# A change to a kernel

A Trainium2 kernel in Tile. Each change is traced through the code before it is run; then its result is given, and at the end why.

## The inputs

From the reference program:

~~~python
D_MODEL = 1024
BATCH = 1
SEQ = 512
DEPTH = 2
GRID_W = 64
CTX_LEN = 256
HEAD_DIM = 64
N_Q_HEADS = 8
N_KV_HEADS = 2
ATTN_WIDTH = N_Q_HEADS * HEAD_DIM
KV_WIDTH = 2 * N_KV_HEADS * HEAD_DIM
CONV_CH = D_MODEL - ATTN_WIDTH
CONF_K = 31
ROPE_AXIS_DIM = HEAD_DIM // 2
ROPE_THETA = 10000.0
Q_BLOCK = 128
EVEN_IN = ATTN_WIDTH + KV_WIDTH + 2 * CONV_CH
SC_K = 3
N_EXPERTS = 16
EC_CAPACITY = 2
EXPERT_FF = 1024
N_MOD = 6
EPS = 1e-6
N_EVEN = (DEPTH + 1) // 2
N_ODD = DEPTH // 2
kernel_name = "hybrid_attn_conformer_shortconv_ec_moe_dit"
_drawn_inputs = setup_inputs
def setup_inputs(seed: int = 0) -> dict:
    key = jax.random.key(seed)
    ks = iter(jax.random.split(key, 32))
    def nrm(shape, s):
        return jax.random.normal(next(ks), shape, jnp.float32) * s
    def gain(shape):
        return 1.0 + nrm(shape, 0.1)
    L, D, E, F = DEPTH, D_MODEL, N_EXPERTS, EXPERT_FF
    return {
        "x": nrm((BATCH, SEQ, D), 1.0),
        "c": nrm((BATCH, D), 1.0),
        "ctx": nrm((BATCH, CTX_LEN, D), 1.0),
        "c_ctx": nrm((D,), 1.0),
        "ada_w": nrm((L, D, N_MOD * D), 0.5 * D ** -0.5),
        "ada_b": nrm((L, N_MOD * D), 0.1),
        "norm1_g": gain((L, D)),
        "norm2_g": gain((L, D)),
        "ev_w_in": nrm((N_EVEN, D, EVEN_IN), D ** -0.5),
        "ev_q_g": gain((N_EVEN, HEAD_DIM)),
        "ev_k_g": gain((N_EVEN, HEAD_DIM)),
        "ev_conv_w": nrm((N_EVEN, CONF_K, CONV_CH), CONF_K ** -0.5),
        "ev_conv_b": nrm((N_EVEN, CONV_CH), 0.02),
        "ev_ln_g": gain((N_EVEN, CONV_CH)),
        "ev_ln_b": nrm((N_EVEN, CONV_CH), 0.02),
        "ev_w_out": nrm((N_EVEN, ATTN_WIDTH + CONV_CH, D), (ATTN_WIDTH + CONV_CH) ** -0.5),
        "sc_w_in": nrm((N_ODD, D, 3 * D), D ** -0.5),
        "sc_conv_w": nrm((N_ODD, SC_K, D), SC_K ** -0.5),
        "sc_w_out": nrm((N_ODD, D, D), D ** -0.5),
        "moe_w_r": nrm((L, D, E), D ** -0.5),
        "moe_w_gate": nrm((L, E, D, F), D ** -0.5),
        "moe_w_up": nrm((L, E, D, F), D ** -0.5),
        "moe_w_down": nrm((L, E, F, D), F ** -0.5),
        "final_g": gain((D,)),
    }
def setup_inputs(seed=0):
    import zlib
    import numpy as np
    out = dict(_drawn_inputs(seed))
    spreads = {}
    factors = {'ctx': 5.438,
     'ev_q_g': 8.0,
     'ev_k_g': 8.0,
     'ev_conv_b': 8.0,
     'ev_ln_g': 2.944,
     'ev_ln_b': 8.0}
    for name, (base, spread) in spreads.items():
        noise = np.random.default_rng([zlib.crc32(name.encode()), seed]).standard_normal(out[name].shape)
        drawn = base * np.exp(spread * noise) if base else spread * noise
        out[name] = jnp.asarray(drawn.astype(out[name].dtype))
    for name, factor in factors.items():
        out[name] = (out[name] * factor).astype(out[name].dtype)
    return out
~~~

## The kernel

This version passes the check below. Parts that the changes do not touch are left out, as marked.

~~~python
from contextlib import ExitStack
import concourse.bass as bass
import concourse.tile as tile
from concourse import mybir
from concourse.masks import make_identity
from concourse._compat import with_exitstack
F32 = mybir.dt.float32
BF16 = mybir.dt.bfloat16
F32R = mybir.dt.float32r
I32 = mybir.dt.int32
U32 = mybir.dt.uint32
AF = mybir.ActivationFunctionType
OP = mybir.AluOpType
AX = mybir.AxisListType
D = 1024
S = 512
KD = D // 128
NT = S // 128
NCTX = 2
NE = 16
EPS = 1e-6
TAPS = 31
GATE = (1, 3, 9, 13)
SCHED = {"order": (
    "sp1 fl0 sp2 Lkv cx fl1 fl2 sp3 u1 cf0 cf1 cf2 Lq0 rt tp0.0 tp0.1 tp0.2 tp0.3 tp0.4 tp0.5 fl3 sp4 u2 "
    "u3 fl4 cf3 cf4 cf5 tp0.6 sp5 tp0.7 tp0.8 Lu1 tp0.9 tp0.10 tp0.11 tp0.12 tp0.13 tp0.14 sp6 fl5 cf7 "
    "cf6 u4 Lg1 tp0.15 tp1.0 sp7 u5 ks kp kr0 tp1.1 tp1.2 tp1.3 tp1.4 fl6 sp8 u6 Lq1 tp1.5 tp1.6 tp1.7 "
    "tp1.8 tp1.9 fl7 tp1.10 kr1 sp9 u7 kh0 kh1 kh2 qs0 qp00 qp01 tp1.11 tp1.12 tp1.13 tp1.14 fl8 fl9 sp10 "
    "kf1 qp03 u8 tp1.15 kh4 kh5 kf0 kf2 kh3 qh00 qh01 qp02 sp11 u9 fl10 kf3 kf4 kf5 qf00 tp2.0 tp2.1 "
    "tp2.2 tp2.3 sp12 u10 qf01 qh02 sc000 rd000 tp2.4 sp13 qh03 tp2.5 tp2.6 fl11 tp2.7 qf02 u11 qf03 "
    "sc001 rd001 sc002 rd002 qs1 tp2.8 fl12 sc003 u12 rd003 sc010 rd010 sc011 rd011 qp10 qp11 tp2.9 "
    "tp2.10 qh10 u13 fl13 qh11 sc012 rd012 sc013 rd013 mn0 mr0 qp12 tp2.11 tp2.12 tp2.13 sc100 rd100 st0 "
    "ex0 st1 ex1 sc101 rd101 sc102 rd102 sc103 rd103 sc110 qp13 rd110 st2 sc111 rd111 pv0 qf10 qf11 st3 "
    "ex2 ad1 st4 tp2.14 tp2.15 qh12 ex3 sc112 rd112 qh13 tp3.0 tp3.1 pv1 pv2 ad2 qf12 fl14 fl15 ex4 sc113 "
    "tp3.2 rd113 ad3 pv3 qf13 st5 ex5 mn1 mr1 sc200 rd200 pv4 st6 ex6 ad4 pv5 ad5 tp3.3 sc201 rd201 sc202 "
    "rd202 st7 ex7 sc203 fl16 fl17 rd203 sc210 rd210 sc211 rd211 tp3.4 pv6 tp3.5 tp3.6 fl18 st8 ex8 sm0 "
    "ad7 fl19 tp3.7 st9 ex9 no0 sc212 rd212 st10 ad8 fl20 ex10 sc213 ad9 tp3.8 fl21 st11 ex11 rd213 mn2 "
    "sc300 rd300 pv7 pv8 pv9 pv10 mr2 st12 st13 st14 ad10 ex12 pv11 ad11 tp3.9 tp3.10 tp3.11 tp3.12 "
    "tp3.13 tp3.14 tp3.15 ln0 ex13 sc301 rd301 sc302 rd302 sc303 rd303 sc310 rd310 sc311 rd311 ln1 ex14 "
    "sm1 pv12 ln2 pv13 no1 ad13 st15 st16 ex15 sc312 rd312 pv14 ad14 ln3 ex16 sc313 rd313 pv15 ad15 ln4 "
    "st17 ex17 mn3 mr3 pv16 ad16 ln5 st18 ex18 g2 pv17 ad17 st19 ex19 rs lw0 lw1 pv18 ws0 st20 ln6 ws1 "
    "ex20 sm2 pv19 pv20 ad19 ln7 ln8 st21 ex21 no2 ad20 st22 ex22 ad21 ln9 ln10 ln11 st23 pv21 pv22 ad22 "
    "ex23 lt0 lt1 lt2 pv23 ad23 fl22 fl23 lt3 "
).split()}
@with_exitstack
def backbone(ctx, tc, x, c, cx, c_ctx, ada_w, ada_b, norm1_g, norm2_g, ev_w_in, ev_q_g, ev_k_g,
             ev_conv_w, ev_conv_b, ev_ln_g, ev_ln_b, ev_w_out, sc_w_in, sc_conv_w, sc_w_out,
             moe_w_r, moe_w_gate, moe_w_up, moe_w_down, final_g, rope_cos, rope_sin, out):
    nc = tc.nc
    pe, act, dve, pool = nc.tensor, nc.scalar, nc.vector, nc.gpsimd
    ctx.enter_context(tc.manual_schedule())
    keep = ctx.enter_context(tc.tile_pool(name="keep", bufs=1))
    ringp = ctx.enter_context(tc.tile_pool(name="ringp", bufs=5))
    bigp = ctx.enter_context(tc.tile_pool(name="bigp", bufs=9))
    wp = ctx.enter_context(tc.tile_pool(name="wp", bufs=3))
    tp = ctx.enter_context(tc.tile_pool(name="tp", bufs=11))
    pp = ctx.enter_context(tc.tile_pool(name="pp", bufs=5))
    sp = ctx.enter_context(tc.tile_pool(name="sp", bufs=4))
    psum = ctx.enter_context(tc.tile_pool(name="psum", bufs=1, space=bass.MemoryType.PSUM))
    cnt = [0]
    def nm(p):
        cnt[0] += 1
        return f"{p}{cnt[0]}"
    def T(shape, dt=F32):
        return tp.tile(shape, dt, tag="t", name=nm("t"))
    def BIG(shape, dt=F32):
        return bigp.tile(shape, dt, tag="big", name=nm("big"))
    def W(shape, dt=F32):
        return wp.tile(shape, dt, tag="w", name=nm("w"))
    def P3(shape, dt=F32):
        return pp.tile(shape, dt, tag="p", name=nm("p"))
    def C4(shape, dt=F32):
        return tp.tile(shape, dt, tag="t", name=nm("t"))
    def RING(shape):
        return ringp.tile(shape, F32, tag="ring", name=nm("ring"))
    slots = [0]
    def SLOT(shape):
        i = slots[0]
        slots[0] += 1
        j = (i if i < 2 else i - 2 if i < 17 else i - 4) % 15
        return BIG(shape) if i in (17, 18) or j >= 8 else RING(shape) if j < 5 else W(shape)
    def PA(shape):
        return psum.tile(shape, F32, tag="pa", name=nm("pa"), bufs=2)
    def PB(shape):
        return psum.tile(shape, F32, tag="pb", name=nm("pb"), bufs=4)
    def SM(shape, dt=F32, tag="sm", bufs=14):
        return sp.tile(shape, dt, tag=tag, name=nm("sm"), bufs=bufs)
    def K(shape, name, dt=F32):
        return keep.tile(shape, dt, tag=name, name=name)
    def bcast_rows(src, n):
        return bass.AP(tensor=src.tensor, offset=src.offset, ap=[[0, 128], [1, n]])
    early = RING([128, 2048])
    used = [0]
    def EARLY(*dims):
        n = 1
        for d in dims:
            n *= d
        a = early[:, used[0]:used[0] + n]
        used[0] += n
        if len(dims) == 1:
            return a
        names = "abc"[:len(dims)]
        return a.rearrange(f"p ({' '.join(names)}) -> p {' '.join(names)}", **dict(zip(names, dims)))
# ... lines 104 to 132 left out
    make_identity(nc, ident)
    ones = K([128, 128], "ones")
    dve.memset(ones, 1.0)
    sel = K([128, 2], "sel")
    dve.memset(sel, 0.0)
# ... lines 138 to 140 left out
    iota = K([128, 128], "iota")
    pool.iota(iota, pattern=[[1, 128]], base=0, channel_multiplier=0, allow_small_or_imprecise_dtypes=True)
    pidx = K([128, 1], "pidx")
    pool.iota(pidx, pattern=[[0, 1]], base=0, channel_multiplier=1, allow_small_or_imprecise_dtypes=True)
    tri = K([128, 128], "tri", BF16)
    dve.tensor_scalar(tri, iota, pidx, None, op0=OP.is_ge)
    ones16 = K([128, 128], "ones16", BF16)
    dve.memset(ones16, 1.0)
    def vec_T(src, n, dst):
        p = PB([128, 128])
        pe.transpose(p[:, 0:n], src[0:n, :], ident[0:n, 0:n])
        dve.tensor_copy(dst, p[:, 0:n])
        return dst
# ... lines 154 to 163 left out
    def ada_finish(l, r, ps):
        st = T([128, 4, 128])
        act.copy(st, ps.rearrange("p (a b) -> p a b", b=128))
        pt = PB([128, 4, 4, 32])
        for cb in range(4):
            pe.transpose(pt[:, cb], st[:, cb, :], ident)
        for b in range(2 if l == 0 and r == 0 else 1):
            dve.tensor_tensor(
                mT[l][b][:, r * 16:(r + 1) * 16].rearrange("p (g a) -> p a g", a=4),
                pt[:, :, :, b],
                vaT[:, l * 48 + r * 16:l * 48 + (r + 1) * 16].rearrange("p (g a) -> p a g", a=4),
                op=OP.add)
    def ada_chunk(l, r, k):
        w = RING([128, 2048])
        nc.sync.dma_start(w, ada_w[l, k * 128:(k + 1) * 128, r * 2048:(r + 1) * 2048])
        return w
    def ada_vec_steps(l, rounds):
        for r in rounds:
# ... lines 182 to 193 left out
            for g in range(4):
                pe.matmul(ps[32 * g:32 * g + 32, :], ones[:, 0:32], acc[g], start=True, stop=True,
                          tile_position=(0, 32 * g))
            ada_finish(l, r, ps)
# ... lines 198 to 213 left out
    def mod_scale(l, b, g0, s0, name):
        a = K([128, KD], name)
        dve.scalar_tensor_tensor(a, mT[l][b][:, s0 * 8:s0 * 8 + 8], 1.0, vaT[:, g0:g0 + 8],
                                 op0=OP.add, op1=OP.mult)
        return a
    def diag4(col):
        dg = T([128, 4, 128])
        dve.tensor_tensor(dg, ident[:, None, :].to_broadcast([128, 4, 128]),
                          col[:, :, None].to_broadcast([128, 4, 128]), op=OP.mult)
        return dg
    def diag_rows(dg):
        p = PB([128, 512])
        pe.matmul(p, ones, dg.rearrange("p a b -> p (a b)"), start=True, stop=True)
        return p
    def row_bcast(col, dst):
        for half in range(2):
            act.copy(dst[half], diag_rows(diag4(col[:, half * 4:half * 4 + 4])))
    def gate_steps(l, G2):
        dg = [diag4(mT[l][0][:, 16 + half * 4:20 + half * 4]) for half in range(2)]
        yield
        for half in range(2):
            G2.append(C4([128, 512]))
            act.copy(G2[half], diag_rows(dg[half]))
        yield
    def router_steps(l, got):
        a2 = mod_scale(l, 0, 112 + l * 8, 4, f"a2_{l}")
        sh2 = mT[l][0][:, 24:32]
        for k in range(KD):
            pool.tensor_scalar(wra[:, k, 0:NE], wr[:, l, k], a2[:, k:k + 1], None, op0=OP.mult)
        wb = T([128, KD, NE])
        dve.tensor_tensor(wb, wr[:, l], sh2[:, :, None].to_broadcast([128, KD, NE]), op=OP.mult)
        ws = SM([128, NE])
        dve.tensor_reduce(ws, wb.rearrange("p k e -> p e k"), axis=AX.X, op=OP.add)
        yield
        pc = PB([128, NE])
        pe.matmul(pc, ones, ws, start=True, stop=True)
        cb = SM([128, NE])
        dve.tensor_copy(cb, pc)
        got += [a2, sh2, cb]
        yield
# ... lines 254 to 262 left out
        for _ in range(3):
# ... lines 264 to 268 left out
    def newton(v, ss, inv, n):
        got = []
        for _ in newton_steps(v, ss, inv, n, got):
            pass
        return got[0]
    def sum_squares(tiles):
        ss = SM([128, len(tiles)])
        for i, a in enumerate(tiles):
            junk = PA([128, D])
            act.activation(junk, a, AF.Square, accum_out=ss[:, i:i + 1])
        return ss
    def rstd_steps(ss, n, got):
        yield from newton_steps(SM([128, n], tag=f"nt{n}", bufs=4), ss, 1.0 / D, n, got)
    def halves_rstd_steps(ss, tiles, got):
        n = len(tiles)
        s2 = SM([128, n])
        ts_ = slice(tiles[0], tiles[0] + n)
        dve.tensor_tensor(s2, ss[:, 0, ts_], ss[:, 1, ts_], op=OP.add)
        yield from rstd_steps(s2, n, got)
    def diag_of(rstd, dg):
        n = rstd.shape[1]
        dve.tensor_tensor(dg[:, 0:n], ident[:, None, :].to_broadcast([128, n, 128]),
                          rstd[:, :, None].to_broadcast([128, n, 128]), op=OP.mult)
    def rstd_diag(tiles, dg):
        n = len(tiles)
        diag_of(newton(SM([128, n], tag=f"nt{n}", bufs=4), sum_squares(tiles), 1.0 / D, n), dg)
        return dg
    def split(hi, lo, src):
        act.copy(hi, src)
        pool.tensor_tensor(lo, src, hi.bitcast(F32), op=OP.subtract)
    def flip(xr, dg, n, k, p, t0=0):
        for t in range(t0, n):
            pe.matmul(p[:, t * 128:(t + 1) * 128], xr[t][:, k * 128:(k + 1) * 128], dg[:, t], start=True, stop=True)
        return p
    def modulate(src, a, sh, hi, lo, hook=None, ks=range(KD), lag=2):
        for k in ks:
            p = src(k)
            f = T([128, p.shape[1]])
            act.activation(f, p, AF.Identity, scale=a[:, k:k + 1], bias=sh[:, k:k + 1])
            dve.tensor_copy(hi(k), f)
            (pool if k % 2 else dve).tensor_tensor(lo(k), f, hi(k).bitcast(F32), op=OP.subtract)
            if hook and k >= lag:
                hook(k - lag)
        if hook:
            for k in range(KD - lag, KD):
                hook(k)
    def mm3(o, terms, first=True, last=True):
        n = len(terms)
        for i, (ah, al, bh, bl) in enumerate(terms):
            pe.matmul(o, ah, bh, start=first and i == 0, stop=False)
            pe.matmul(o, ah, bl, start=False, stop=False)
            pe.matmul(o, al, bh, start=False, stop=last and i == n - 1)
    def load_piece(src, c0, slot=None):
        w = (slot or RING)([128, KD, 256])
        nc.sync.dma_start(w, src[:, c0:c0 + 256].rearrange("(k p) n -> p k n", p=128))
        return w
    def split_cols(w, j):
        hl = W([128, 2, KD, 128], F32R)
        split(hl[:, 0], hl[:, 1], w[:, :, j * 128:(j + 1) * 128])
        return hl[:, 0], hl[:, 1]
    def split_rows(w, kh):
        hl = W([128, 2, 4, 256], F32R)
        split(hl[:, 0], hl[:, 1], w[:, kh * 4:(kh + 1) * 4, :])
        return hl[:, 0], hl[:, 1]
    def run_units(units, ahead=2, done=None):
        done = done or {}
        for i in range(min(ahead, len(units))):
            if i not in done:
                done[i] = units[i][0]()
        for i, (_, run) in enumerate(units):
            if i + ahead < len(units):
                done[i + ahead] = units[i + ahead][0]()
            run(done.pop(i))
    def chan_mm(p, w, Hh, Hl, mid=None):
        for kh in range(2):
            mm3(p, [(w[0][:, k], w[1][:, k], Hh[k], Hl[k]) for k in range(kh * 4, kh * 4 + 4)],
                first=(kh == 0), last=(kh == 1))
            if kh == 0 and mid:
                mid()
    def tok_mm(p, w, kh, Zh, Zl, n, first, last):
        for k in range(4):
            for t in range(n):
                ts_ = slice(t * 128, (t + 1) * 128)
                z = kh * 4 + k
                mm3(p[:, t], [(Zh[z][:, ts_], Zl[z][:, ts_], w[0][:, k], w[1][:, k])],
                    first=(first and k == 0 and t % 2 == 0), last=(last and k == 3 and t % 2 == 1))
    dg0 = rstd_diag(h, T([128, NT, 128]))
    xT = [BIG([128, 4, S]) for _ in range(2)]
    for i, _ in enumerate(ada_steps([(0, 0, k) for k in range(KD)], 0)):
        for k in {3: (0, 1), 4: (2, 3), 5: (4, 5), 6: (6, 7)}.get(i, ()):
            (act.copy if k % 2 else dve.tensor_copy)(xT[k // 4][:, k % 4], flip(h, dg0, NT, k, PB([128, S])))
    adas = ada_steps([(0, r, k) for r in (1, 2) for k in range(KD)] + [(1, 0, k) for k in range(KD)], 2)
    def fill(n):
        for _ in range(n):
            next(adas, None)
    a1 = mod_scale(0, 0, 96, 1, "a1_0")
    ac = mod_scale(0, 1, 96, 1, "ac_0")
    win = ev_w_in[0]
    pu0 = load_piece(win, 768, BIG)
    pg0 = load_piece(win, 1280, BIG)
    hc = BIG([128, 2, D])
    nc.sync.dma_start(hc, cx[0].rearrange("(t p) d -> p t d", p=128))
    hch = [hc[:, t] for t in range(NCTX)]
    hnh = [BIG([128, 4, S], F32R) for _ in range(2)]
    hnl = [BIG([128, 4, S], F32R) for _ in range(2)]
    Hh = [hnh[k // 4][:, k % 4] for k in range(KD)]
    Hl = [hnl[k // 4][:, k % 4] for k in range(KD)]
    raws = {"u0": pu0, "g0": pg0}
    first = {}
    def first_mm(p, w):
        def f(k):
            mm3(p, [(w[0][:, k], w[1][:, k], Hh[k], Hl[k])], first=(k == 0), last=(k == KD - 1))
        return f
# ... lines 382 to 387 left out
    MID = TAPS // 2
# ... lines 389 to 408 left out
    def E(name, after, fn):
        ev[name] = (after, fn)
# ... lines 411 to 414 left out
    for i in range(24):
        E(f"fl{i}", [f"fl{i - 1}"] if i else [], lambda: fill(1))
    qt = BIG([128, NT, 512])
    kvt = BIG([128, NT + NCTX, 256])
    ck = {}
    def load(name, c0):
        raws[name] = load_piece(win, c0)
    for i, (n_, c0) in enumerate((("kv", 512), ("q0", 0), ("u1", 1024), ("g1", 1536), ("q1", 256))):
        E(f"L{n_}", [], lambda n_=n_, c0=c0: load(n_, c0))
    def glu_units(j):
        def run_u(w):
            if j == 0:
                ck["u"] = first_p
                return
            ck["u"] = PB([128, S])
            chan_mm(ck["u"], w, Hh, Hl)
        def run_g(w):
            psg = PB([128, S])
            chan_mm(psg, w, Hh, Hl)
            sg = T([128, S])
            act.activation(sg, psg, AF.Sigmoid)
            gpads[j] = T([128, S])
            dve.tensor_tensor(gpads[j], ck["u"], sg, op=OP.mult)
        return [(lambda: split_cols(raws[f"u{j // 2}"], j % 2), run_u),
                (lambda: split_cols(raws[f"g{j // 2}"], j % 2), run_g)]
    def ctx_prep():
        ck["d"] = rstd_diag(hch, BIG([128, NCTX, 128]))
        ck["h"] = BIG([128, KD, 256], F32R)
        ck["l"] = BIG([128, KD, 256], F32R)
    def ctx_flip(k):
        modulate(lambda k: flip(hch, ck["d"], NCTX, k, PB([128, 256])), ac, mT[0][1][:, 0:8], lambda k: ck["h"][:, k], lambda k: ck["l"][:, k], ks=[k])
    E("cx", [], ctx_prep)
    for k in range(KD):
        E(f"cf{k}", ["cx"], lambda k=k: ctx_flip(k))
    def kv_unit(kh):
        def run(w):
            if kh == 0:
                ck["p"] = PA([128, NT, 256])
                ck["c"] = PA([128, NCTX, 256])
            tok_mm(ck["p"], w, kh, Hh, Hl, NT, kh == 0, kh == 1)
            tok_mm(ck["c"], w, kh, [ck["h"][:, k] for k in range(KD)], [ck["l"][:, k] for k in range(KD)], NCTX,
                   kh == 0, kh == 1)
            if kh == 1:
                act.copy(kvt[:, 0:NT], ck["p"])
                act.copy(kvt[:, NT:NT + NCTX], ck["c"])
        return (lambda: split_rows(raws["kv"], kh), run)
    def q_unit(i, kh):
        def run(w):
            if kh == 0:
                ck["p"] = PA([128, NT, 256])
            tok_mm(ck["p"], w, kh, Hh, Hl, NT, kh == 0, kh == 1)
            if kh == 1:
                act.copy(qt[:, :, i * 256:(i + 1) * 256], ck["p"])
        return (lambda: split_rows(raws[f"q{i}"], kh), run)
    rs = {}
    def head_rstd(tag, srcs, nhead):
        n = len(srcs) * nhead
        ss = SM([128, n], tag=f"ss{tag}", bufs=1)
        for t, a in enumerate(srcs):
            sq = T([128, nhead, 64])
            act.activation(sq, a.rearrange("p (a b) -> p a b", b=64), AF.Square)
            dve.tensor_reduce(ss[:, t * nhead:(t + 1) * nhead], sq, axis=AX.X, op=OP.add)
        vv = SM([128, n], tag=f"nt{tag}", bufs=1)
        rs[tag] = SM([128, n], tag=f"rs{tag}", bufs=1)
        dve.tensor_copy(rs[tag], newton(vv, ss, 1.0 / 64, n))
    def k_stats():
        head_rstd("k", [kvt[:, t, 0:128] for t in range(NT + NCTX)], 2)
    def q_stats(half):
        head_rstd(f"q{half}", [qt[:, t, half * 256:(half + 1) * 256] for t in range(NT)], 4)
    tabs = []
    def rope_tables():
        for i in range(2):
            tb = G5[:, i * 512:(i + 1) * 512].rearrange("p (a b c) -> p a b c", a=4, b=NT)
            g1 = qkg[:, i * 64:i * 64 + 32]
            g2 = qkg[:, i * 64 + 32:i * 64 + 64]
            for n_, (cs, g) in enumerate(((0, g1), (1, g2), (0, g2), (1, g1))):
                pool.tensor_tensor(tb[:, n_], cst[:, cs], g[:, None, :].to_broadcast([128, NT, 32]), op=OP.mult)
            tabs.append(tb)
    def rope(x1, x2, tb, u, d1, d2):
        pool.tensor_tensor(u[0], x1, tb[0], op=OP.mult)
        pool.tensor_tensor(u[1], x2, tb[1], op=OP.mult)
        pool.tensor_tensor(u[2], x2, tb[2], op=OP.mult)
        pool.tensor_tensor(u[3], x1, tb[3], op=OP.mult)
        pool.tensor_tensor(d1, u[0], u[1], op=OP.subtract)
        pool.tensor_tensor(d2, u[2], u[3], op=OP.add)
    KA = BIG([128, 2, (NT + NCTX) * 128], F32R)
    KB = BIG([128, 2, (NT + NCTX) * 128], F32R)
    dve.tensor_copy(KB[64:128], ones[64:128, 0:1][:, :, None].to_broadcast([64, 2, (NT + NCTX) * 128]))
    QT = [BIG([128, 4, S], F32R) for _ in range(2)]
    NK = NT + NCTX
    kk = {}
    def k_prep():
        kn = kk["n"] = P3([128, NK, 2, 64])
        dve.tensor_tensor(kn, kvt[:, :, 0:128].rearrange("p t (a b) -> p t a b", b=64),
                          rs["k"].rearrange("p (t a) -> p t a", a=2)[:, :, :, None].to_broadcast([128, NK, 2, 64]),
                          op=OP.mult)
        kr = kk["r"] = P3([128, NK, 2, 64])
        dve.tensor_tensor(kr[:, NT:].rearrange("p t a b -> p (t a) b"), kn[:, NT:].rearrange("p t a b -> p (t a) b"),
                          qkg[:, 64:128][:, None, :].to_broadcast([128, 2 * NCTX, 64]), op=OP.mult)
    def k_rope(a):
        kn, kr = kk["n"], kk["r"]
        u = T([128, 4, NT, 32])
        rope(kn[:, 0:NT, a, 0:32], kn[:, 0:NT, a, 32:64], [tabs[1][:, i] for i in range(4)],
             [u[:, i] for i in range(4)], kr[:, 0:NT, a, 0:32], kr[:, 0:NT, a, 32:64])
    def k_halves(t):
        k2 = kk[t] = T([128, 2, 3, 64], F32R)
        src = kk["r"][:, t]
        act.copy(k2[:, :, 0:2], src[:, :, None, :].to_broadcast([128, 2, 2, 64]))
        dve.tensor_tensor(k2[:, :, 2], src, k2[:, :, 0].bitcast(F32), op=OP.subtract)
    def k_flip(t):
        k2 = kk[t]
        p = PB([128, 2, 2, 128])
        for kv in range(2):
            pe.transpose(p[:, kv, 0], k2[:, kv, 0:2].bitcast(F32).rearrange("p a b -> p (a b)"), ident)
            pe.transpose(p[0:64, kv, 1], k2[:, kv, 2].bitcast(F32), ident)
        act.copy(KA[:, :, t * 128:(t + 1) * 128], p[:, :, 0])
        act.copy(KB[0:64, :, t * 128:(t + 1) * 128], p[0:64, :, 1])
    E("rt", [], rope_tables)
    E("ks", ["u5"], k_stats)
    E("kp", ["ks"], k_prep)
    for a in range(2):
        E(f"kr{a}", ["kp", "rt"], lambda a=a: k_rope(a))
    for t in range(NK):
        E(f"kh{t}", ["kr0", "kr1"] if t < NT else ["kp"], lambda t=t: k_halves(t))
        E(f"kf{t}", [f"kh{t}"], lambda t=t: k_flip(t))
    qq = {}
    def q_prep(half, t):
        hs = slice(half * 4, half * 4 + 4)
        q_ = P3([128, 2, 4, 64])
        qn, qr = q_[:, 0], q_[:, 1]
        qq[half, t] = qr
        dve.tensor_tensor(qn, qt[:, t].rearrange("p (a b) -> p a b", b=64)[:, hs],
                          rs[f"q{half}"][:, t * 4:t * 4 + 4][:, :, None].to_broadcast([128, 4, 64]), op=OP.mult)
        u = T([128, 4, 4, 32])
        rope(qn[:, :, 0:32], qn[:, :, 32:64], [tabs[0][:, i, t][:, None, :].to_broadcast([128, 4, 32]) for i in range(4)],
             [u[:, i] for i in range(4)], qr[:, :, 0:32], qr[:, :, 32:64])
    def q_halves(half, t):
        q2 = T([128, 4, 2, 64], F32R)
        act.copy(q2[:, :, 0], qq[half, t])
        dve.tensor_tensor(q2[:, :, 1], qq[half, t], q2[:, :, 0].bitcast(F32), op=OP.subtract)
        qq[half, t] = q2
    def q_flip(half, t):
        q2 = qq[half, t]
        p = PB([128, 4, 128])
        for i in range(4):
            pe.transpose(p[:, i], q2[:, i].bitcast(F32).rearrange("p a b -> p (a b)"), ident)
        act.copy(QT[half][:, :, t * 128:(t + 1) * 128], p)
    for half in range(2):
        E(f"qs{half}", [f"u{(7, 11)[half]}"], lambda half=half: q_stats(half))
        for t in range(NT):
            E(f"qp{half}{t}", [f"qs{half}", "rt"], lambda half=half, t=t: q_prep(half, t))
            E(f"qh{half}{t}", [f"qp{half}{t}"], lambda half=half, t=t: q_halves(half, t))
            E(f"qf{half}{t}", [f"qh{half}{t}"], lambda half=half, t=t: q_flip(half, t))
    units = (glu_units(0) + glu_units(1) + [kv_unit(0), kv_unit(1), q_unit(0, 0), q_unit(0, 1)] + glu_units(2)
             + [q_unit(1, 0), q_unit(1, 1)] + glu_units(3))
    src = ("u0", "g0", "u0", "g0", "kv", "kv", "q0", "q0", "u1", "g1", "q1", "q1", "u1", "g1")
    ws = dict(first)
    def split_unit(i):
        ws[i] = units[i][0]()
# ... lines 574 to 579 left out
    def ln_steps():
        def fold(srcs):
            p = PB([128, S])
            for j in range(4):
                pe.matmul(p[32 * j:32 * j + 32], ones[:, 0:32], srcs[j], start=True, stop=True,
                          tile_position=(0, 32 * j))
            sm_ = T([128, S])
            act.copy(sm_, p)
            return sm_
        part = fold(accs)
        pm = PB([128, S])
        pe.matmul(pm, sel[:, 0:1].to_broadcast([128, 128]), part, start=True, stop=True)
        mean = T([128, S])
        act.copy(mean, pm)
        yield
        for j in range(4):
# ... lines 596 to 605 left out
        for t in range(NT):
            pe.matmul(pv[:, t:t + 1], part[:, t * 128:(t + 1) * 128], sel[:, 0:1], start=True, stop=True)
        rstd = newton(SM([128, NT], tag="nt4", bufs=4), pv, 1.0 / S, NT)
        yield
        py = diag_rows(diag4(rstd))
        yy = T([128, S])
        act.copy(yy, py)
        yield
        for j in range(4):
# ... lines 615 to 617 left out
    NLN = 12
    for i in range(NLN):
        E(f"ln{i}", [f"ln{i - 1}"] if i else [f"tp{j}.15" for j in range(4)], lambda: next(ln))
    def ln_tail(j):
        act.activation(accs[j], accs[j], AF.Silu, scale=vbT[:, 4 + j:5 + j], bias=vbT[:, 8 + j:9 + j])
        dve.tensor_copy(gh[:, j], accs[j])
        dve.tensor_tensor(gl[:, j], accs[j], gh[:, j].bitcast(F32), op=OP.subtract)
    NP = 4
    mm = [EARLY(NT, 64) for _ in range(2)]
    for m_ in mm:
        pool.memset(m_, 0.0)
    msk = K([128, 2], "msk")
    pool.memset(msk, 0.0)
    pool.memset(msk[64:68, 1:2], 1.0)
    pool.memset(msk[64:66, 1:2], 0.0)
    pool.memset(msk[64:66, 0:1], 1.0)
    mx, sb, qb, pts, pos, acc = {}, {}, {}, {}, {}, {}
    def score(pr, n_, t):
        hh = 2 * pr + n_
        g = hh // 4
        ts_ = slice(t * 128, (t + 1) * 128)
        def mm2(o, ks_):
            pe.matmul(o, QT[g][:, hh % 4, ts_], KA[:, g, ks_], start=True, stop=False)
            pe.matmul(o, QT[g][0:64, hh % 4, ts_], KB[0:64, g, ks_], start=False, stop=True)
        if pr == 0:
            s_ = PA([128, 2, S])
            sb[pr, n_, t] = sf = s_.rearrange("p a b -> p (a b)")[:, 0:NK * 128]
            mm2(sf[:, 0:S], slice(0, S))
            mm2(sf[:, S:NK * 128], slice(S, NK * 128))
            return
        sb[pr, n_, t] = PB([128, S])
        mm2(sb[pr, n_, t], slice(0, S))
        if t % 2 == 0:
            sb[hh] = PB([128, 2, 256])
        mm2(sb[hh][:, t % 2], slice(S, NK * 128))
    def reduce(pr, n_, t):
        if pr not in mx:
            mx[pr] = SM([128, 2, 2, NT], bufs=2, tag="mx")
            if pr == 0:
                dve.memset(mx[pr], -3.0e38)
        dve.tensor_reduce(mx[pr][:, n_, 0, t:t + 1], sb.pop((pr, n_, t)), axis=AX.X, op=OP.max)
        if pr and t % 2:
            dve.tensor_reduce(mx[pr][:, n_, 1, t - 1:t + 1], sb.pop(2 * pr + n_), axis=AX.X, op=OP.max)
    def max_neg(pr):
        m_ = mm[pr % 2]
        v = mx[pr]
        dve.tensor_tensor(v[:, :, 0], v[:, :, 0], v[:, :, 1], op=OP.max)
        hi = m_[:, :, 0:4].rearrange("p t (n w) -> p n w t", w=2)
        dve.tensor_scalar(hi[:, :, 0].bitcast(F32R), v[:, :, 0], -1.0, None, op0=OP.mult)
        dve.scalar_tensor_tensor(hi[:, :, 1].bitcast(F32R), v[:, :, 0], -1.0, hi[:, :, 0], op0=OP.mult,
                                 op1=OP.subtract)
    def max_rows(pr):
        m_ = mm[pr % 2]
        p = PB([128, S])
        for t in range(NT):
            pe.matmul(p[64:128, t * 128:(t + 1) * 128], m_[:, t], ident, start=True, stop=True, tile_position=(0, 64))
        for n_ in range(2):
            hh = 2 * pr + n_
            qb[hh] = T([128, S], F32R)
            act.copy(qb[hh][0:64], QT[hh // 4][0:64, hh % 4].bitcast(F32))
            act.activation(qb[hh][64:128], p[64:128], AF.Copy, scale=msk[64:128, n_:n_ + 1])
    def score_T(pr, kt):
        g = pr // 2
        ks_ = slice(kt * 128, (kt + 1) * 128)
        p = pts[pr, kt] = PA([128, 2, S])
        for n_ in range(2):
            hh = 2 * pr + n_
            pe.matmul(p[:, n_], KA[:, g, ks_], QT[g][:, hh % 4], start=True, stop=False)
            pe.matmul(p[:, n_], KB[:, g, ks_], qb[hh], start=False, stop=True)
    def expo(pr, kt):
        p = pts[pr, kt]
        pts[pr, kt] = P3([128, 2, S])
        act.activation(pts[pr, kt], p, AF.Exp, scale=0.125)
    def apply_v(pr, kt):
        g = pr // 2
        if kt == 0:
            pos[pr] = PB([128, S])
        pt = pts[pr, kt]
        for n_ in range(2):
            pe.matmul(pos[pr][64 * n_:64 * n_ + 64], kvt[:, kt, 128 + g * 64:192 + g * 64], pt[:, n_],
                      start=(kt == 0), stop=(kt == NK - 1), tile_position=(0, 64 * n_))
        if kt == NK - 1:
            po = pos[pr]
            pos[pr] = T([128, S])
            act.copy(pos[pr], po)
    def key_sum(pr, kt):
        if kt == 1:
            acc[pr] = P3([128, 2, S])
        eng = dve if (pr, kt) == (NP - 1, NK - 1) else pool
        eng.tensor_tensor(acc[pr], pts[pr, 0] if kt == 1 else acc[pr], pts[pr, kt], op=OP.add)
    rws = {}
    def attn_sums(pr):
        sums = PB([128, NT, 2])
        for t in range(NT):
            for n_ in range(2):
                pe.matmul(sums[:, t, n_:n_ + 1], acc[pr][:, n_, t * 128:(t + 1) * 128], ones[:, 0:1], start=True,
                          stop=True)
        rinv = SM([128, NT, 2], tag="rinv", bufs=2)
        dve.reciprocal(rinv, sums)
        rws[pr] = T([128, NT, 2, 64])
        act.copy(rws[pr], rinv[:, :, :, None].to_broadcast([128, NT, 2, 64]))
    def attn_out(pr):
        rr = PB([128, S])
        for t in range(NT):
            pe.matmul(rr[:, t * 128:(t + 1) * 128], rws[pr][:, t].rearrange("p a b -> p (a b)"), ident, start=True,
                      stop=True)
        o = T([128, S])
        dve.tensor_tensor(o, pos[pr], rr, op=OP.mult)
        act.copy(mh[:, pr], o)
        dve.tensor_tensor(ml[:, pr], o, mh[:, pr].bitcast(F32), op=OP.subtract)
    wout = {}
    def out_load(i):
        wout[i] = load_piece(ev_w_out[0], i * 256)
    def out_split(i):
        wout.setdefault("s", {})[i] = split_rows(wout[i], 1)
    kf = [f"kf{t}" for t in range(NK)]
    for pr in range(NP):
        g = pr // 2
        for n_ in range(2):
            for t in range(NT):
                E(f"sc{pr}{n_}{t}", kf + [f"qf{g}{t}"] + [f"sc{pr}{n_}{t - 1}"] * (t > 0),
                  lambda a=(pr, n_, t): score(*a))
                E(f"rd{pr}{n_}{t}", [f"sc{pr}{n_}{t}"], lambda a=(pr, n_, t): reduce(*a))
        E(f"mn{pr}", [f"rd{pr}{n_}{t}" for n_ in range(2) for t in range(NT)] + [f"mn{pr - 1}"] * (pr > 0),
          lambda pr=pr: max_neg(pr))
        E(f"mr{pr}", [f"mn{pr}"] + [f"mr{pr - 1}"] * (pr > 0), lambda pr=pr: max_rows(pr))
        for kt in range(NK):
            n = pr * NK + kt
            E(f"st{n}", [f"mr{pr}"] + [f"st{n - 1}"] * (n > 0), lambda a=(pr, kt): score_T(*a))
            E(f"ex{n}", [f"st{n}"] + [f"ex{n - 1}"] * (n > 0), lambda a=(pr, kt): expo(*a))
            E(f"pv{n}", [f"ex{n}"] + [f"pv{n - 1}"] * (n > 0), lambda a=(pr, kt): apply_v(*a))
            if kt:
                E(f"ad{n}", [f"ex{n}"] + [f"ad{n - 1}"] * (kt > 1), lambda a=(pr, kt): key_sum(*a))
        if pr < NP - 1:
            E(f"sm{pr}", [f"ad{pr * NK + NK - 1}"], lambda pr=pr: attn_sums(pr))
            E(f"no{pr}", [f"sm{pr}", f"pv{pr * NK + NK - 1}"], lambda pr=pr: attn_out(pr))
    for j in range(4):
        E(f"lt{j}", [f"ln{NLN - 1}", f"ex{NP * NK - 1}"], lambda j=j: ln_tail(j))
    wout["G2"], wout["r"] = [], []
    gates, router = gate_steps(0, wout["G2"]), router_steps(0, wout["r"])
    E("g2", ["fl7"], lambda: [next(gates) for _ in range(2)])
    E("rs", ["fl15"], lambda: [next(router) for _ in range(2)])
    for i in range(2):
        E(f"lw{i}", [], lambda i=i: out_load(i))
        E(f"ws{i}", [f"lw{i}", "sp13"], lambda i=i: out_split(i))
    mh = BIG([128, 4, S], F32R)
    ml = BIG([128, 4, S], F32R)
    gh = BIG([128, 4, S], F32R)
    gl = BIG([128, 4, S], F32R)
    if "deps" in SCHED:
        SCHED["deps"].update({n_: a for n_, (a, _) in ev.items()})
    for n_ in SCHED["order"]:
        ev[n_][1]()
    def out_proj(l, wout, zh, zl, ow, G2, halves=(0, 1), extra=None, before=(), done=None):
        ssp = SM([128, 4, NT], tag="ssp", bufs=1)
        extra = extra or {}
        pa = {}
        ps = {}
        def unit(i, second):
            def prep():
                if i not in ow:
                    ow[i] = load_piece(wout, i * 256)
                return split_rows(ow[i], halves[second])
            def run(w):
                cs = slice(i * 256, (i + 1) * 256)
                if not second:
                    pa[i] = PA([128, NT, 256])
# ... lines 785 to 790 left out
                for th in range(2):
                    dve.tensor_tensor(o[th], pa[i][:, 2 * th:2 * th + 2],
                                      G2()[i // 2][:, (i % 2) * 256:(i % 2) * 256 + 256][:, None, :].to_broadcast([128, 2, 256]), op=OP.mult)
                    dve.tensor_tensor(hall[:, 2 * th:2 * th + 2, cs], hall[:, 2 * th:2 * th + 2, cs], o[th],
                                      op=OP.add)
# ... lines 796 to 799 left out
        def logits_flip(i):
            for k in (2 * i, 2 * i + 1):
                p = PB([128, S])
                for t in range(NT):
                    pe.transpose(p[:, t * 128:(t + 1) * 128], h[t][:, k * 128:(k + 1) * 128], ident)
                hT[k] = T([128, S])
                (act.copy if k % 2 else dve.tensor_copy)(hT[k], p)
        def logits_mm(i):
            if i == 0:
                ps["l"] = PB([128, 128])
            pl = ps["l"]
            for k in (2 * i, 2 * i + 1):
                for t in range(NT):
                    pe.matmul(pl[32 * t:32 * t + 32, :], wra[:, k], hT[k][:, t * 128:(t + 1) * 128],
                              start=(k == 0), stop=(k == KD - 1), tile_position=(0, 32 * t))
        after = {(1, 1): [(logits_flip, 0)], (2, 0): [(logits_mm, 0), (logits_flip, 1)], (3, 0): [(logits_mm, 1)],
                 (3, 1): [(logits_flip, 2)]}
        run_units(list(before) + [unit(i, b) for i0 in (0, 2) for b in (False, True) for i in (i0, i0 + 1)], done=done)
        logits_mm(2)
        logits_flip(3)
# ... lines 820 to 823 left out
    route0 = out_proj(0, ev_w_out[0], zh, zl, {0: wout[0], 1: wout[1]}, lambda: wout["G2"], (1, 0),
                      extra={(0, False): [(attn_sums, NP - 1)], (1, False): [(attn_out, NP - 1)]},
                      done=wout["s"])
    def moe(l, setup, route):
        a2, sh2, cb = setup
        ssp, pl = route
        lg = T([128, 128])
        act.copy(lg, pl)
        pt = PB([128, NT, 32])
        pe.transpose(pt.rearrange("p a b -> p (a b)"), lg, ident)
# ... lines 834 to 836 left out
        lt = SM([128, NT, NE], tag="sel", bufs=2)
        dve.tensor_tensor(lt, pt[:, :, 0:NE], rstd[:, :, None].to_broadcast([128, NT, NE]), op=OP.mult)
        dve.tensor_tensor(lt, lt, cb[:, None, :].to_broadcast([128, NT, NE]), op=OP.add)
        mx = SM([128, NT])
        dve.tensor_reduce(mx, lt, axis=AX.X, op=OP.max)
# ... lines 842 to 844 left out
        dve.tensor_tensor(af.rearrange("p (b h) e -> p h b e", h=2), lt.rearrange("p (h b) e -> p h b e", h=2),
                          mx.rearrange("p (h b) -> p h b", h=2)[:, :, :, None].to_broadcast([128, 2, 2, NE]),
                          op=OP.subtract)
        act.activation(af, af, AF.Exp)
# ... lines 849 to 851 left out
        dve.reciprocal(rc, sm)
        dve.tensor_tensor(af, af, rc[:, :, None].to_broadcast([128, NT, NE]), op=OP.mult)
        pq = PB([128, 256])
        for b in range(2):
# ... lines 856 to 889 left out
        pr_ = PB([128, NT, 2, NE])
        pe.matmul(pr_.rearrange("p a m b -> p (a m b)"), tri, taken.rearrange("p a m b -> p (a m b)"), start=True,
                  stop=False)
        for t in range(NT - 1):
            pe.matmul(pr_[:, t + 1:], ones16, taken[:, t:t + 1].to_broadcast([128, NT - 1 - t, 2, NE]), start=False,
                      stop=False)
        pe.matmul(pr_[:, :, 1], ones16[0:NE], larger[:, None, :].to_broadcast([NE, NT, NE]), start=False, stop=True)
        place = T([128, NT, 2, NE])
        dve.tensor_tensor(place, pr_, taken, op=OP.mult)
        slot = SM([128, NT, NE], tag="sel", bufs=2)
        dve.tensor_tensor(slot, place[:, :, 0], place[:, :, 1], op=OP.add)
        xr2 = []
        def one_hot(pair, scale=None):
            m_ = T([128, NT, 128])
            for t in range(NT):
                for par in range(2):
                    e = 2 * pair + par
                    o = m_[:, t, par * 64:par * 64 + 64]
                    if scale is None:
                        dve.tensor_scalar(o, iota[:, 1:65], slot[:, t, e:e + 1], None, op0=OP.is_equal)
                    else:
                        dve.tensor_scalar(o, iota[:, 1:65], slot[:, t, e:e + 1], scale(t, e), op0=OP.is_equal,
                                          op1=OP.mult)
            return m_
        def spread(pair, m_):
# ... lines 915 to 917 left out
            C = T([128, S], F32R)
# ... lines 919 to 926 left out
        def split_out(y, gate, yh, yl, dhs):
            for dh in dhs:
                act.activation(yh[:, dh], y[:, dh], AF.Copy, scale=gate)
                dve.scalar_tensor_tensor(yl[:, dh], y[:, dh], gate, yh[:, dh].bitcast(F32), op0=OP.mult,
                                         op1=OP.subtract)
        def gather(pair, Pm):
            pa = [PA([128, 4, 128]) for _ in range(2)]
            xs = [C4([128, 4, 128]) for _ in range(2)]
            def part(ks):
                for k in ks:
                    for t in range(NT):
                        pe.matmul(pa[k // 4][:, k % 4], (xr2 if pair else h)[t][:, k * 128:(k + 1) * 128], Pm[:, t],
                                  start=(t == 0), stop=(t == NT - 1))
                for k in ks:
                    dve.tensor_scalar(xs[k // 4][:, k % 4], pa[k // 4][:, k % 4], a2[:, k:k + 1], sh2[:, k:k + 1],
                                      op0=OP.mult, op1=OP.add)
            return xs, part
        def scatter(C, yh, yl, tiles=range(NT), dhs=range(2), beside=iter(())):
            for t in tiles:
                for dh in dhs:
                    ds = slice(dh * 512, (dh + 1) * 512)
                    p = PB([128, 512])
                    for y in (yh, yl):
                        pe.matmul(p, C[:, t * 128:(t + 1) * 128], y[:, dh], start=(y is yh), stop=(y is yl))
                    dve.tensor_tensor(h[t][:, ds], h[t][:, ds], p, op=OP.add)
                    next(beside, None)
# ... lines 953 to 965 left out
        def halves(ps, lhs, w, k):
            for f in range(2):
                pe.matmul(ps[64 * f:64 * f + 64, :], lhs, w[:, f * 512:(f + 1) * 512], start=(k == 0),
                          stop=(k == KD - 1), tile_position=(0, 64 * f))
        slots[0] = 0
# ... lines 971 to 1028 left out
        def down_half(dh):
            po = PB([128, 512])
            for kk in (0, 4):
                w = SLOT([128, 4, 512])
                nc.sync.dma_start(w, moe_w_down[l, e, kk * 128:(kk + 4) * 128, dh * 512:(dh + 1) * 512]
                                  .rearrange("(k p) n -> p k n", p=128))
                for k in range(4):
                    pe.matmul(po[ps_], hT[:, k, (kk // 4) * 64:(kk // 4) * 64 + 64], w[:, k], start=(kk + k == 0),
                              stop=(kk + k == KD - 1), tile_position=(0, 64))
            dve.tensor_tensor(y[ps_, dh], po[ps_], G5[ps_, dh * 512:(dh + 1) * 512], op=OP.mult)
            split_out(y, gate, *prev[1:], (dh,))
        def squares(dh, t):
            act.activation(PA([128, 512]), h[t][:, dh * 512:(dh + 1) * 512], AF.Square, accum_out=ss[:, dh, t:t + 1])
        def second_half(tiles, beside=iter(())):
            for t in tiles:
                scatter(*prev, (t,), (1,), beside)
                squares(1, t)
            return ss
# ... lines 1047 to 1061 left out
    def diag_steps(tiles):
        got = []
        yield from halves_rstd_steps(ss, tiles, got)
        diag_of(got[0], dg1[:, tiles[0]:])
    steps = diag_steps((0, 1))
    last((2, 3), steps)
    for _ in steps:
        pass
    for _ in diag_steps((2, 3)):
# ... lines 1071 to 1077 left out
    def x_flipped(k):
        if k % 4 == 0:
            for j in range(k, k + 4):
                xT[j] = flip(h, dg1, 2, j, PB([128, S]))
            for j in range(k, k + 4):
                flip(h, dg1, NT, j, xT[j], 2)
        return xT[k]
# ... lines 1085 to 1091 left out
        def __init__(self, buf):
            self.buf = buf
        def __getitem__(self, k):
            return self.buf[k // 4][:, k % 4]
    zh, zl = Z(zhb), Z(zlb)
    def sc_unit(j, i):
        def prep():
            if j % 2 == 0 and j:
                praw[i] = load_piece(sc_w_in[0], (D, 2 * D, 0)[i] + (j // 2) * 256)
            return split_cols(praw[i], j % 2)
# ... lines 1102 to 1140 left out
    def finish_steps(ss, tiles):
        got = []
        yield from halves_rstd_steps(ss, tiles, got)
        for i, t in enumerate(tiles):
            rstd = got[0][:, i:i + 1]
            act.activation(hf[t][:, lo_], hf[t][:, lo_], AF.Copy, scale=rstd)
            if t < 2:
                act.activation(hf[t][:, up], hf[t][:, up], AF.Copy, scale=rstd)
            else:
                dve.scalar_tensor_tensor(hf[t][:, up], h[t][:, up], rstd, fg[:, up], op0=OP.mult, op1=OP.mult)
            nc.sync.dma_start(out[0, t * 128:(t + 1) * 128, :], hf[t])
# ... lines 1152 to 1156 left out
    for _ in steps:
        pass
    for _ in finish_steps(ss, (2, 3)):
        pass
_INS = ['x', 'c', 'ctx', 'c_ctx', 'ada_w', 'ada_b', 'norm1_g', 'norm2_g', 'ev_w_in', 'ev_q_g', 'ev_k_g',
        'ev_conv_w', 'ev_conv_b', 'ev_ln_g', 'ev_ln_b', 'ev_w_out', 'sc_w_in', 'sc_conv_w', 'sc_w_out',
        'moe_w_r', 'moe_w_gate', 'moe_w_up', 'moe_w_down', 'final_g', 'rope_cos', 'rope_sin']
_OUTS = [((1, 512, 1024), 'float32')]
def _rope_tables():
    import numpy as _np
    f = _np.float32
    pos = _np.arange(S)
    row, col = (pos // 64).astype(f), (pos % 64).astype(f)
    inv = _np.power(f(10000.0), -_np.arange(0, 32, 2).astype(f) / f(32)).astype(f)
    ang = _np.concatenate([row[:, None] * inv, col[:, None] * inv], axis=-1).astype(f)
    return _np.cos(ang).astype(f), _np.sin(ang).astype(f)
def kernel(**inputs):
# ... lines 1174 to 1182 left out
    for name in _INS:
        a = _np.ascontiguousarray(inputs[name])
        arrays[f"in_{name}_dram"] = a
        args.append(nc.dram_tensor(f"in_{name}_dram", a.shape, _mybir.dt.from_np(a.dtype), kind="ExternalInput").ap())
    for i, (shape, dtype) in enumerate(_OUTS):
        dt = _mybir.dt.from_np(_np.dtype(dtype))
        args.append(nc.dram_tensor(f"out_{i}_dram", shape, dt, kind="ExternalOutput").ap())
# ... lines 1190 to 1195 left out
~~~

## The check

Each version is built for the chip and then run in the instruction-level simulator with its race detector on. The run must end, and the outputs must be finite and agree with the reference within bounds. A version can fail by a data race, a semaphore race, a deadlock, NaN or inf, wrong values, a read of memory that it has not written, or a refusal by the build. The simulator fills memory that was never written with NaN and refuses most reads of bytes that still belong to an earlier tile. Tile gives a tile its slot at its first write; tiles of one tag take their slots in the order in which the code first writes them, while other ready work may be reordered; a deadlock over slots is found when the kernel is built.

## Change 1, to the kernel above

~~~diff
--- before.py
+++ after.py
@@ -32,7 +32,7 @@
     "tp2.10 qh10 u13 fl13 qh11 sc012 rd012 sc013 rd013 mn0 mr0 qp12 tp2.11 tp2.12 tp2.13 sc100 rd100 st0 "
     "ex0 st1 ex1 sc101 rd101 sc102 rd102 sc103 rd103 sc110 qp13 rd110 st2 sc111 rd111 pv0 qf10 qf11 st3 "
     "ex2 ad1 st4 tp2.14 tp2.15 qh12 ex3 sc112 rd112 qh13 tp3.0 tp3.1 pv1 pv2 ad2 qf12 fl14 fl15 ex4 sc113 "
-    "tp3.2 rd113 ad3 pv3 qf13 st5 ex5 mn1 mr1 sc200 rd200 pv4 st6 ex6 ad4 pv5 ad5 tp3.3 sc201 rd201 sc202 "
+    "tp3.2 rd113 kz ad3 pv3 qf13 st5 ex5 mn1 mr1 sc200 rd200 pv4 st6 ex6 ad4 pv5 ad5 tp3.3 sc201 rd201 sc202 "
     "rd202 st7 ex7 sc203 fl16 fl17 rd203 sc210 rd210 sc211 rd211 tp3.4 pv6 tp3.5 tp3.6 fl18 st8 ex8 sm0 "
     "ad7 fl19 tp3.7 st9 ex9 no0 sc212 rd212 st10 ad8 fl20 ex10 sc213 ad9 tp3.8 fl21 st11 ex11 rd213 mn2 "
     "sc300 rd300 pv7 pv8 pv9 pv10 mr2 st12 st13 st14 ad10 ex12 pv11 ad11 tp3.9 tp3.10 tp3.11 tp3.12 "
@@ -497,8 +497,14 @@
         pool.tensor_tensor(u[3], x1, tb[3], op=OP.mult)
         pool.tensor_tensor(d1, u[0], u[1], op=OP.subtract)
         pool.tensor_tensor(d2, u[2], u[3], op=OP.add)
-    KA = BIG([128, 2, (NT + NCTX) * 128], F32R)
-    KB = BIG([128, 2, (NT + NCTX) * 128], F32R)
+    kab = [BIG([128, 2048], F32R) for _ in range(2)]
+    KA, KB = [b[:, 0:1536].rearrange("p (a b) -> p a b", a=2) for b in kab]
+    KZ = [kab[1][:, 1536:2048], kab[0][:, 1536:1792]]
+    for z in KZ:
+        dve.tensor_scalar(z[64:128], ones[64:128, 0:1].to_broadcast([64, z.shape[1]]), 0.0, None, op0=OP.mult)
+    def next_head():
+        for z, ks_ in zip(KZ, (slice(0, S), slice(S, NK * 128))):
+            dve.tensor_copy(z[0:64], KB[0:64, 1, ks_].bitcast(F32))
     dve.tensor_copy(KB[64:128], ones[64:128, 0:1][:, :, None].to_broadcast([64, 2, (NT + NCTX) * 128]))
     QT = [BIG([128, 4, S], F32R) for _ in range(2)]
     NK = NT + NCTX
@@ -529,6 +535,7 @@
             pe.transpose(p[0:64, kv, 1], k2[:, kv, 2].bitcast(F32), ident)
         act.copy(KA[:, :, t * 128:(t + 1) * 128], p[:, :, 0])
         act.copy(KB[0:64, :, t * 128:(t + 1) * 128], p[0:64, :, 1])
+        act.copy(KZ[t // NT][0:64, t % NT * 128:t % NT * 128 + 128], p[0:64, 0, 1])
     E("rt", [], rope_tables)
     E("ks", ["u5"], k_stats)
     E("kp", ["ks"], k_prep)
@@ -638,7 +645,7 @@
         ts_ = slice(t * 128, (t + 1) * 128)
         def mm2(o, ks_):
             pe.matmul(o, QT[g][:, hh % 4, ts_], KA[:, g, ks_], start=True, stop=False)
-            pe.matmul(o, QT[g][0:64, hh % 4, ts_], KB[0:64, g, ks_], start=False, stop=True)
+            pe.matmul(o, QT[g][:, hh % 4, ts_], KZ[ks_.start // S], start=False, stop=True)
         if pr == 0:
             s_ = PA([128, 2, S])
             sb[pr, n_, t] = sf = s_.rearrange("p a b -> p (a b)")[:, 0:NK * 128]
@@ -735,7 +742,7 @@
         g = pr // 2
         for n_ in range(2):
             for t in range(NT):
-                E(f"sc{pr}{n_}{t}", kf + [f"qf{g}{t}"] + [f"sc{pr}{n_}{t - 1}"] * (t > 0),
+                E(f"sc{pr}{n_}{t}", kf + [f"qf{g}{t}"] + [f"sc{pr}{n_}{t - 1}"] * (t > 0) + ["kz"] * (pr == 2),
                   lambda a=(pr, n_, t): score(*a))
                 E(f"rd{pr}{n_}{t}", [f"sc{pr}{n_}{t}"], lambda a=(pr, n_, t): reduce(*a))
         E(f"mn{pr}", [f"rd{pr}{n_}{t}" for n_ in range(2) for t in range(NT)] + [f"mn{pr - 1}"] * (pr > 0),
@@ -753,6 +760,7 @@
             E(f"no{pr}", [f"sm{pr}", f"pv{pr * NK + NK - 1}"], lambda pr=pr: attn_out(pr))
     for j in range(4):
         E(f"lt{j}", [f"ln{NLN - 1}", f"ex{NP * NK - 1}"], lambda j=j: ln_tail(j))
+    E("kz", [f"sc1{n_}{NT - 1}" for n_ in range(2)], next_head)
     wout["G2"], wout["r"] = [], []
     gates, router = gate_steps(0, wout["G2"]), router_steps(0, wout["r"])
     E("g2", ["fl7"], lambda: [next(gates) for _ in range(2)])
~~~

### Trace

1. The diff, hunk by hunk.
   - `SCHED["order"]`: a new event `kz` between `rd113` and `ad3`.
   - Key buffers: `KA` and `KB` become the first 1536 columns of two `BIG([128, 2048], F32R)` tiles `kab`. `KZ` is the tails, 512 columns of `kab[1]` and 256 of `kab[0]`. A DVE `tensor_scalar` zeroes rows 64 to 127 of each tail during set-up. `next_head` is defined.
   - `k_flip`: an added ACT copy from PSUM into `KZ` rows 0 to 63.
   - `score`: the second matmul of `mm2` goes from 64 rows of `KB` to 128 rows of `KZ`.
   - `sc2..` events gain the dependency `kz`, and `kz` is registered to run `next_head`.

2. Order of `kz`. The order list has `sc103`, `sc110`, `sc111`, `sc112`, `sc113`, `tp3.2`, `rd113`, `kz`, and later `mn1 mr1 sc200`. All pair-0 and pair-1 scores are therefore written before `kz`, and every pair-2 and pair-3 score after it. `score` uses `g = hh // 4`: pairs 0 and 1 give heads 0 to 3 and g = 0; pairs 2 and 3 give g = 1. The contents of `KZ` match g in each phase. The WAR on PE reads goes through access tracking on `KZ`, whose PE readers come earlier in the code.

3. Indices of `KZ`. In `k_flip`, t = 0 gives `KZ[0]` columns 0 to 127, t = 3 columns 384 to 511, t = 4 `KZ[1]` columns 0 to 127, and t = 5 columns 128 to 255. In `mm2`, `slice(0, S)` gives 0 // 512 = 0 and width 512; `slice(S, NK * 128)` gives 512 // 512 = 1 and width 256, which equals the output width. `next_head` copies `KB[0:64, 1, 0:512]` and `[512:768]` into tails of the same widths. Nothing is out of bounds.

4. Values. `QT` rows 0 to 63 hold q high and rows 64 to 127 q low, from `q2[:, i]` flattened and transposed. With rows 64 to 127 of `KZ` at 1.0 * 0.0 = 0, the second matmul adds q high times k low, as before. The transposed source `p[0:64, 0, 1]` is kv 0's low half, written by the `pe.transpose` with kv = 0 in the same function. `score_T` still reads `KB[:, g, ks_]`, whose ones rows are still written.

5. Legality. The zeroing is a DVE SBUF write with one SBUF input, `ones[64:128, 0:1]`, and both sides start at partition 64. `next_head` reads and writes from partition 0. The ACT copy reads PSUM, which the Trainium skill's PSUM page allows for ScalarE. The score matmul has both operands at partition 0 with K = 128. Each tile is 2048 * 4 = 8192 bytes, the size of `BIG([128, 4, S])`, so the slot size does not grow.

6. First writes of the `big` tag. Is the moment at which `kab[0]` takes a slot unchanged? Before the change `KA` was first written by `act.copy(KA[:, :, ...])` in `k_flip`, first at `kf1`, well after `u7`. `KB` was first written in set-up by the ones copy. Now `for z in KZ:` writes `kab[1]` and then `kab[0]` in set-up. The tile holding `KA` therefore takes a slot before any event runs. The pool has `bufs=9`, so the live tiles need counting.

7. Tiles of `big` before the key buffers: `xT` (2), `pu0`, `pg0`, `hc`, `hnh` (2), `hnl` (2). That is nine, all slots. Lines 382 to 387 are left out; they stand where `Hh` and `Hl` get filled. The printed code shows no later use of this first `xT`, so its two slots are taken as free by the time of the key buffers, the most favourable reading. `kab[1]` takes one and `kab[0]` the other. Both stay live: `KA` and `KB` are read by `score_T` up to `st23`.

8. Events by hand: `sp1 fl0 sp2 Lkv cx fl1 fl2 sp3 u1 cf0`.
   - `sp2` is taken as unit 2's split, the last reader of `u0` by the `src` tuple, so `pu0` frees. The definition of `sp` events is left out, but `split_unit` and `src` fix the use.
   - `cx` runs `ctx_prep`: `rstd_diag` writes `BIG([128, NCTX, 128])`, which takes `pu0`'s slot.
   - `sp3` is the last reader of `g0`, so `pg0` frees.
   - `cf0` runs `modulate` with k = 0: `dve.tensor_copy(hi(k), f)` first-writes `ck["h"]` in `pg0`'s slot. Then the even k sends `lo(k)` to DVE, the first write of `ck["l"]`.
   - Live at that write: `hc`, four `hn` tiles, `kab[1]`, `kab[0]`, the context diagonal, `ck["h"]`. That is nine, and `ck["l"]` is the tenth.

9. The same count for the passing code: `hc`, four `hn` tiles, `KB`, the diagonal, `ck["h"]`, `ck["l"]`, exactly nine. The pool was full to the slot at `cf0`, consistent with that version building. The change adds one live tile there.

10. Could a slot free up for `ck["l"]`? `hn` tiles are read by `chan_mm` and `tok_mm` up to `u13`. `ck["h"]` is read by the context matmuls of `u4` and `u5`. `hc` and the diagonal are read by `flip(hch, ck["d"], ...)` in every `cf` event; the order puts `cf7 cf6` last, after `u2`, `u3` and `cf3` to `cf5`. So the earliest release depends on PE flips written after the blocked DVE instruction.

11. Can PE reach those flips with DVE stopped at `cf0`'s low half? The code runs under `tc.manual_schedule()`, so DVE is taken in the written order. `u3`'s `dve.tensor_tensor(gpads[j], ck["u"], sg, ...)` sits behind the block on DVE, and it is the first write of a `t` tile. The `f` tile of `cf3` has the same tag and is written later, so it must wait for that first write. Without `f`, ACT leaves the PSUM tiles of `cf3` and later unread. `pb` has four buffers, with `ck["u"]` of `u2` still held. The flips of `cf3`, `cf4` and `cf5` would fill the other three, and `cf7` and `cf6` get none. The release of `hc` therefore waits on DVE, and DVE waits on that release: a cycle.

12. Would ready work moved ahead break the cycle? Even if the `gpads` product went first, each `f` tile is held until its own low half is written, and every low half waits on the slot of `ck["l"]`. `f` tiles pile up in the 11 buffers of `t` beside `gpads[0]`, `gpads[1]` and tap data. That route is not closed exactly, since `tap` is left out, but it offers little relief.

13. Remaining places. The added ACT reader of `p` in `k_flip` follows directly and extends no PSUM lifetime past that event. `kz` allocates no tile and depends only on earlier instructions, so it adds no cycle of its own.

14. Weighing. Values, indices and the `kz` ordering hold. The one fault is the early first write of `kab[0]`, which puts ten live tiles on nine slots at `cf0`, with the release behind the blocked write. The forecast is a slot deadlock found at the build.

Verdict before the run: it deadlocks (chance of passing: 10 in 100).

### Result

The version deadlocked.

~~~text
DeadlockException: Deadlock detected!
Tile big82_425 (needed by I-476, InstTensorTensor from kernel.py::309) is waiting for a slot of tag 'big' of pool 'bigp' (bufs=9); all of that tag's slots are held by big41_295, big42_297, big43_298, big44_299, big45_300, big58_363, big59_364, big73_400, big81_424.
Tile pb107_593 (needed by I-594, InstMatmult from kernel.py::301) is waiting for a slot of tag 'pb' of pool 'psum' (bufs=4); all of that tag's slots are held by pb100_526, pb101_551, pb105_586, pb70_390.
Tile ring112_616 (needed by I-617, InstDMACopy from kernel.py::323) is waiting for a slot of tag 'ring' of pool 'ringp' (bufs=5); all of that tag's slots are held by ring104_580, ring1_81, ring72_398, ring95_491, ring98_517.
If the tiles on a line above must be live at the same time, raise bufs= for their tag or give some of them another tag.
  line 1198, in kernel: with _tile.TileContext(nc) as tc:
~~~

## Trying a fix

Steps 6 to 8 found this fault. big82_425, wanted at kernel.py::309, is the low context half; big58_363 and big59_364 match the key buffers among nine holders. The repair is to return the first write of `kab[0]` to `kf1`, yet zero its tail before scoring.

~~~diff
--- before.py
+++ after.py
@@ -501,6 +501,7 @@
     KA, KB = [b[:, 0:1536].rearrange("p (a b) -> p a b", a=2) for b in kab]
     KZ = [kab[1][:, 1536:2048], kab[0][:, 1536:1792]]
-    for z in KZ:
+    def zero_tail(z):
         dve.tensor_scalar(z[64:128], ones[64:128, 0:1].to_broadcast([64, z.shape[1]]), 0.0, None, op0=OP.mult)
+    zero_tail(KZ[0])
     def next_head():
         for z, ks_ in zip(KZ, (slice(0, S), slice(S, NK * 128))):
@@ -537,4 +538,6 @@
         act.copy(KB[0:64, :, t * 128:(t + 1) * 128], p[0:64, :, 1])
         act.copy(KZ[t // NT][0:64, t % NT * 128:t % NT * 128 + 128], p[0:64, 0, 1])
+        if t == NT:
+            zero_tail(KZ[1])
     E("rt", [], rope_tables)
     E("ks", ["u5"], k_stats)
~~~

`kab[0]` is again first written by ACT at `kf1`, after `u5` ends the context reads, so `cf0` has nine live tiles. At `kf1` the four `hn` tiles, `kvt`, `qt` and both key tiles make eight. `kf4` zeroes all 256 tail columns before `sc000`, which needs every `kf`. The new risk is one DVE instruction there, needing no slot; a hidden fault in the widened matmul or `kz` remains possible but less likely. Chance of passing: 88 in 100.

The patched version passed the check.

The run confirms that the slot fault is gone and that `kz` and the widened matmul agree with the reference; the patched version was not run on a chip. It cures the fault: ACT again writes the `KA` tile first at `kf1`, and the tail is zeroed at `kf4`. Nothing of the change is given up, and no other printed place needs mending.

## Why change 1 failed

A tile takes its slot at its first write, a rule stated in the check's text, and every live tile of a tag counts against its `bufs`. What protected `cf0` before the change was that `KA` had no set-up write: its first came in `kf1`, after `u5`, `cf6` and `cf7`, when the context tiles had had their last reads.

On a chip. The build stops while the instructions are being ordered, so no program exists and nothing reaches a chip.

The trace in hindsight. The forecast was right, for the right cause; step 8 decided it, and steps 6 and 9 hold with it.

Step 11 is false in "The flips of `cf3`, `cf4` and `cf5` would fill the other three": at most one of them holds a `pb` slot. By the numbering, pb100 and pb101 are likely `u2` and `u3` (526 to 551 leaves room for the 24 matmuls of `chan_mm`), pb105 is likely `cf3`, and pb107, the waiter, `cf4`. pb70 predates the diagonal big73; its owner is not printed. The cycle stands.

Steps 7, 8 and 12 rested on left-out lines. The holder list settles steps 7 and 8, since by the numbering no `xT`, `pu0` or `pg0` tile is in it; step 12's `t` pile-up stays unsettled.

To carry over. When a change moves a tile's first write earlier in a scheduled order, count the live tiles of its tag from the new first write up to the old one, against `bufs`.
